# A change to a kernel

A Trainium2 kernel in Tile. Each change is traced through the code before it is run; then its result is given, and at the end why.

## The inputs

From the reference program:

~~~python
D_MODEL = 1024
BATCH = 1
SEQ = 256
DEPTH = 4
GRID_W = 64
CTX_LEN = 256
N_MIXERS = 3
D_FF = 4 * D_MODEL
RMS_EPS = 1e-6
ROPE_BASE = 10000.0
Q_BLOCK = 128
FOURIER_GROUPS = 4
DIFF_HEADS = D_MODEL // 128
DIFF_HEAD_DIM = D_MODEL // (2 * DIFF_HEADS)
DIFF_V_DIM = 2 * DIFF_HEAD_DIM
MLA_HEADS = 16
MLA_NOPE_DIM = 64
MLA_ROPE_DIM = 32
MLA_V_DIM = 64
MLA_Q_RANK = 256
MLA_KV_RANK = 128
MLA_DOWN = MLA_Q_RANK + MLA_KV_RANK + MLA_ROPE_DIM
N_FOURIER = (DEPTH + 2) // 3
N_DIFF = (DEPTH + 1) // 3
N_MLA = DEPTH // 3
DEPTH_2 = 1
N_META = 16
MIX_WIDTH = D_MODEL
POOL_WIDTH = MIX_WIDTH // 2
POOL_WINDOWS = (2, 4, 8, 16)
N_POOL_GROUPS = 4
POOL_GROUP = POOL_WIDTH // N_POOL_GROUPS
GLA_HEADS = 4
GLA_VDIM = MIX_WIDTH - POOL_WIDTH
GLA_HEAD_V = GLA_VDIM // GLA_HEADS
GLA_KDIM = GLA_VDIM // 2
GLA_HEAD_K = GLA_KDIM // GLA_HEADS
GATE_RANK = 16
GATE_NORMALIZER = 16.0
CHUNK = 64
N_GROUPS = 4
EXPERTS_PER_GROUP = 4
N_EXPERTS = N_GROUPS * EXPERTS_PER_GROUP
EPS = 1e-6
def setup_inputs(seed=0):
    out = dict(first_inputs(seed))
    for name, value in second_inputs(seed + 1).items():
        if name != "x":
            out[name + "_2"] = value
    return out
def setup_inputs(seed=0):
    import zlib
    import numpy as np
    out = dict(_drawn_inputs(seed))
    spreads = {}
    factors = {'diff_lambda_q1': 7.6,
     'diff_subln_g': 3.131,
     'mla_q_norm_g': 8.0,
     'mla_kv_norm_g': 8.0,
     'b_router_group_2': 21.829,
     'b_router_expert_2': 4.819}
    for name, (base, spread) in spreads.items():
        noise = np.random.default_rng([zlib.crc32(name.encode()), seed]).standard_normal(out[name].shape)
        drawn = base * np.exp(spread * noise) if base else spread * noise
        out[name] = __import__('jax').numpy.asarray(drawn.astype(out[name].dtype))
    for name, factor in factors.items():
        out[name] = (out[name] * factor).astype(out[name].dtype)
    return out
~~~

## The kernel

This version passes the check below. Parts that the changes do not touch are left out, as marked.

~~~python
import math
from collections import deque
from contextlib import ExitStack
from itertools import chain
import numpy as np
import concourse.bass as bass
import concourse.tile as tile
from concourse import mybir
from concourse.masks import make_identity
F32 = mybir.dt.float32
F32R = mybir.dt.float32r
I32 = mybir.dt.int32
# ... lines 13 to 16 left out
P = 128
D = 1024
NT = D // P
LAT = 256
TOK = 512
FF = 4096
EPS = 1e-6
UC = 1024
BANKS = {"a": 3, "b": 2, "w": 3}
HL_BUFS = 5
RAW_BUFS = 4
META = 16
# ... lines 29 to 35 left out
def _rows(w, kt):
    n = w.shape[1]
    return w.reshape(kt, P, n).transpose(1, 0, 2).reshape(P, kt * n)
# ... lines 39 to 107 left out
def second_units(u, mt):
# ... lines 109 to 114 left out
    for c in (0, 512):
        for q in range(4):
            u.append((UC, lambda i, c=c, q=q: _rows(i["w_out_2"][0][q * 256:(q + 1) * 256, c:c + 512], 2)))
    for e in range(16):
        for q in range(4):
            u.append((UC, lambda i, e=e, q=q: _rows(np.concatenate(
# ... lines 121 to 134 left out
def _tables():
# ... lines 136 to 140 left out
    s0 = sin[:, :P].copy()
    s0[:, 0] = 0
    c2 = np.concatenate([cos[:, :P], s0, nyq, np.zeros((256, P - 1))], axis=1)
    t["dft_ch"] = _rows(c2, 2).astype(np.float32)
    t["dft_seq"] = _rows(np.concatenate([cos, sin], axis=1), 2).astype(np.float32)
    t["dft_half"] = _rows(np.concatenate([cos[:, :P + 1], np.zeros((256, 1)), s0], axis=1), 2).astype(np.float32)
# ... lines 147 to 151 left out
    t["rope_diff"] = np.concatenate([np.tile(c, (2, 1)), np.tile(s, (2, 1))], axis=1)
    c, s = _rope(4, 32)
    t["rope_mla"] = np.concatenate([s, c, c, s])
    start = np.ones((P, SEQ2), np.float32)
    start[:, [0] + [e + 1 for e in CHUNK_ENDS[:-1]]] = 0
    t["chunk_start"] = start
    i = np.arange(P)
    causal = (i[:, None] <= i[None, :]) & (i[:, None] // 64 == i[None, :] // 64)
    t["iota"] = np.tile(np.arange(1, P + 1, dtype=np.float32)[None], (P, 1))
    t["upto"] = (i[:, None] <= i[None, :]).astype(np.float32)
    t["causal"] = causal.astype(np.int32)
    return t
# ... lines 164 to 170 stand in the diff
    a["g_mix"] = _cols(i["norm_mix_g"])
    a["g_mlp"] = _cols(i["norm_mlp_g"])
    a["g_last"] = _cols(np.stack([i["final_g"], i["norm_mix_w_2"][0]]))
    a["four_b"] = _cols(i["fourier_b"])
    lam = np.stack([i["diff_lambda_q1"][0], i["diff_lambda_q2"][0],
                    i["diff_lambda_k1"][0], i["diff_lambda_k2"][0]])
    a["lam"] = np.broadcast_to(lam[None], (P, 4, 64))
    a["subln"] = i["diff_subln_g"][0][:, None]
    a["g_q"] = _cols(i["mla_q_norm_g"][0])
    a["g_kv"] = _cols(i["mla_kv_norm_g"][0])
    a["meta"] = _rows(i["meta_tokens_2"].T, 8)
    a["gate_up"] = i["w_gate_up_2"][0]
# ... lines 183 to 188 left out
    a["router"] = _rows(np.concatenate([i["w_router_group_2"][0], i["w_router_expert_2"][0]], axis=1), 8)
    a["g_out"] = np.broadcast_to(i["final_norm_w_2"][None], (P, D))
    a["route_b"] = np.broadcast_to(rb[None], (P, 20))
    units = _weight_units(stages)
# ... lines 193 to 199 left out
class Weights:
    def __init__(s, b, widths):
# ... lines 202 to 204 left out
        s.raw, s.hl = {}, {}
# ... lines 206 to 209 left out
    def load(s):
        while s.loaded < len(s.widths) and s.loaded < s.done + RAW_BUFS + len(s.more):
            u = s.loaded
            k = (u - s.start) % (RAW_BUFS + len(s.more)) - RAW_BUFS
            if k < 0:
                s.raw[u] = s.b.fix.tile([P, UC], F32, name=f"raw{u}", tag="raw", bufs=RAW_BUFS)
            else:
                s.raw[u] = s.more[k]
            w = s.widths[u]
            step = 512 if s.more and u == s.start else w
            for c in range(0, w, step):
                s.b.nc.sync.dma_start(s.raw[u][:, c:c + step], s.b.a["ws"][bass.ds(s.rows[u], P), c:c + step])
            s.loaded += 1
    def piece(s):
# ... lines 224 to 226 left out
        if s.part == 0:
            s.hl[u] = tuple(s.b.fix.tile([P, UC], F32R, name=f"{n}{u}", tag=n, bufs=HL_BUFS)
# ... lines 229 to 232 left out
        hi, lo = s.hl[u]
        s.b.split(s.raw[u][:, c], hi[:, c], lo[:, c])
        s.part += 1
        if s.part * step >= w:
            s.part = 0
            s.done += 1
            del s.raw[u]
            s.load()
        return True
    def tick(s, n=3):
        for _ in range(n):
            if not s.piece():
                break
    def take(s):
# ... lines 247 to 250 left out
        return s.hl[u]
    def free(s, n=1):
        for _ in range(n):
            del s.hl[s.freed]
            s.freed += 1
class Builder:
    def __init__(s, ctx, tc, a, out, stages, dump):
        s.ctx, s.tc, s.nc, s.a, s.out, s.dump = ctx, tc, tc.nc, a, out, dump
        nc = s.nc
        s.fix = ctx.enter_context(tc.tile_pool(name="fix", bufs=1))
        s.ps = ctx.enter_context(tc.tile_pool(name="ps", bufs=1, space=PSUM))
        s.stages = stages
        s.cond = s.const("cond", [P, 8, 2])
        widths = [c for c, _ in _weight_units(stages)]
        s.w = Weights(s, widths[:len(widths) - EXPERT_UNITS] if 4 in stages else widths)
# ... lines 266 to 272 stand in the diff
        s.ident = s.fix.tile([P, P], F32, name="ident")
        make_identity(nc, s.ident)
        s.ones = s.fix.tile([P, 32], F32, name="ones")
        nc.vector.memset(s.ones, 1.0)
        t = s.fix.tile([P, TOK], F32, name="thirty", tag="tmp", bufs=4)
        nc.vector.memset(t, 1.0 / 32)
        s.thirty_r = s.fix.tile([P, P], F32R, name="thirty_r")
        nc.vector.tensor_copy(s.thirty_r, t[:, :P])
        s.eps = s.fix.tile([P, 1], F32, name="eps")
        nc.vector.memset(s.eps, EPS)
        s.hhi = s.fix.tile([P, NT, TOK + 2], F32R, name="hhi")
        s.hlo = s.fix.tile([P, NT, TOK + 2], F32R, name="hlo")
        s.scale, s.behind = None, []
# ... lines 286 to 291 left out
        s.modt, s.amod = {}, {}
        s.acc = {}
    def const(s, name, shape, pool=None, dt=F32):
        t = (pool or s.fix).tile(shape, dt, name=f"c_{name}")
        v = t
        if len(shape) == 3:
            v = t.rearrange("p a b -> p (a b)")
        src = s.a[name]
        if len(src.shape) == 3:
            src = src.rearrange("p a b -> p (a b)")
        s.nc.sync.dma_start(v, src)
        return t
    def bank(s, name, tag):
        return s.ps.tile([P, TOK], F32, name=name, tag=tag, bufs=BANKS[tag])
    def split(s, src, hi, lo):
        s.nc.scalar.copy(hi, src)
        return s.nc.vector.tensor_sub(lo, src, hi.bitcast(F32))
    def mm(s, out, terms, start=True, stop=True):
        n = len(terms)
        for i, (lh, ll, rh, rl) in enumerate(terms):
            f, l = start and i == 0, stop and i == n - 1
            s.nc.tensor.matmul(out, lh, rh, start=f, stop=False)
            s.nc.tensor.matmul(out, ll, rh, start=False, stop=False)
            last = s.nc.tensor.matmul(out, lh, rl, start=False, stop=l)
        return last
    def streams(s, n):
        return [(r, slice(r * LAT, (r + 1) * LAT)) for r in range(n // LAT)]
    def sq_acc(s, src, q=0):
        n = src.shape[-1]
        k, acc, last = s.acc.get(q, (0, None, None))
        tag, bufs = ("acc", 2) if k == 0 else ("sq", 3)
        new = s.fix.tile([P, SEQ2], F32, name="sq", tag=tag, bufs=bufs)[:, :n]
        s.nc.scalar.activation(new, src, AF.Square)
        if k == 0:
            acc = new
        elif k < NT - 1:
            s.added = s.nc.vector.tensor_add(acc, acc, new).ins
        else:
            last = new
        s.acc[q] = (k + 1, acc, last)
        if s.scale is not None:
            hi, lo, a = s.hhi[:, k, LAT:TOK], s.hlo[:, k, LAT:TOK], s.scale[:, k, 0:1]
            s.nc.scalar.activation(hi, src, AF.Copy, scale=a)
            s.behind.append((lo, src, a, hi.bitcast(F32)))
            if k < 5 or k > 5:
                with ExitStack() as ctx:
                    if k > 5:
                        ctx.enter_context(s.tc.issue_after(s.added))
                    for v in s.behind:
                        s.nc.vector.scalar_tensor_tensor(*v, op0=ALU.mult, op1=ALU.subtract)
                s.behind = []
    def col_rsqrt(s, accs, n, ch, name, tag="b"):
# ... lines 344 to 350 left out
        rs = s.fix.tile([P, 4], F32, name=f"rs_{name}", tag="rs", bufs=4)
# ... lines 352 to 356 left out
    def row_rsqrt(s, accs, n, ch, name, tag="b"):
        rs = s.col_rsqrt(accs, n, ch, name, tag)
# ... lines 359 to 364 left out
    def rsqrt(s, out, src, scale, eps=None):
        nc, (p, w) = s.nc, src.shape
        v = s.fix.tile([P, 16], F32, name="rsv", tag="rsv", bufs=4)[:p, :w]
        q = s.fix.tile([P, 16], F32, name="rsq", tag="rsq", bufs=4)[:p, :w]
        if eps is None:
            root = nc.scalar.activation(q, src, AF.Sqrt, bias=s.eps[:p], scale=scale)
            nc.vector.tensor_scalar(v, src, scale, EPS, op0=ALU.mult, op1=ALU.add)
        else:
            nc.vector.scalar_tensor_tensor(v, src, scale, eps, op0=ALU.mult, op1=ALU.add)
# ... lines 374 to 377 left out
        return root.ins, nc.vector.scalar_tensor_tensor(out, v, 1.5, q, op0=ALU.add, op1=ALU.mult).ins
    def rstd(s, n, name, q=0):
        _, acc, last = s.acc.pop(q)
        return s.row_rsqrt([acc, last], n, D, name)
    def norm_h(s, q, a, b, name):
# ... lines 383 to 385 left out
        for ct in range(NT):
            u = s.fix.tile([P, LAT], F32, name="u", tag="u", bufs=3)
            hi, lo = s.hhi[:, ct, c], s.hlo[:, ct, c]
            nc.vector.scalar_tensor_tensor(u, s.x[:, ct, c], a[:, ct, q:q + 1], r[:, :LAT], op0=ALU.mult, op1=ALU.mult)
            nc.scalar.activation(hi, u, AF.Identity, bias=b[:, ct, q:q + 1])
            nc.vector.scalar_tensor_tensor(lo, u, b[:, ct, q:q + 1], hi.bitcast(F32), op0=ALU.add, op1=ALU.subtract)
    def norm_mix(s, l):
        return lambda q: s.norm_h(q, s.amod[l][:, 0], s.modt[l][:, 0:8], f"mix{l}")
    def norm_mlp(s, l):
        return lambda q: s.norm_h(q, s.amod[l][:, 1], s.modt[l][:, 24:32], f"mlp{l}")
    def late_mix(s, l):
        b = s.fix.tile([P, NT, 2], F32, name="fb32", tag="fb32")
        s.fb = tuple(s.fix.tile([P, NT, 2], F32R, name=f"fb{q}", tag=f"fb{q}") for q in range(2))
        s.nc.vector.memset(b, 0.0)
        s.nc.vector.tensor_scalar(b[:, :, 0], s.modt[l][:, 0:8, 0], 16.0, None, op0=ALU.mult)
        s.split(b, *s.fb)
        s.scale = s.amod[l][:, 0]
        def after(q):
            _, acc, last = s.acc.pop(q)
            s.scale, s.late = None, s.col_rsqrt([acc, last], LAT, D, f"mix{l}{q}")
        return after
    def late_norm(s, l):
        b = s.modt[l][:, 24:32, 0:1].to_broadcast([P, NT, 2])
        s.split(b, s.hhi[:, :, TOK:], s.hlo[:, :, TOK:])
        s.scale = s.amod[l][:, 1]
        def after(q):
            s.scale, s.late = None, s.rstd(LAT, f"mlp{l}{q}", q)
        return after
    def mod_steps(s, l, pool, parts=((0, 1), (2, 3), (4, 5)), bufs=4):
        nc = s.nc
        raws, order = deque(), deque((c, kt) for part in parts for kt in range(NT) for c in part)
        def load():
            if order:
                c, kt = order.popleft()
                raws.append(pool.tile([P, UC], F32, name=f"mw{l}_{c}{kt}", tag="mraw", bufs=bufs))
                s.mod_dma = nc.sync.dma_start(raws[-1], s.a["mod_w"][l, kt * P:(kt + 1) * P, c * UC:(c + 1) * UC])
        s.mod_tiles(l)
        for _ in range(bufs):
            load()
        for part in parts:
            m = len(part)
            n = m * LAT
            ps = s.bank(f"mod{l}_{part[0]}", "a")
            for kt in range(NT):
                ws = [raws.popleft() for _ in part]
                for j in range(4):
                    nc.tensor.matmul(ps[32 * j:32 * j + 32, :n], s.csilu[:, 2 * kt:2 * kt + 32], ws[j * m // 4][:, j * n % UC:j * n % UC + n],
# ... lines 433 to 439 stand in the diff
            s.mod_rows(l, part[0], m, sb)
            yield
    def mod_tiles(s, l):
        if l not in s.modt:
            s.modt[l] = s.fix.tile([P, 48, 2], F32, name=f"modt{l}", tag="modt", bufs=3)
            s.amod[l] = s.fix.tile([P, 2, NT, 2], F32, name=f"amod{l}", tag="amod", bufs=3)
    def mod_rows(s, l, c, m, sb):
        nc = s.nc
        tp = s.bank(f"modtp{l}_{c}", "b")
        for q in range(2 * m):
            nc.tensor.transpose(tp[:, q * P:(q + 1) * P], sb[:, q * P:(q + 1) * P], s.ident)
        v = tp[:, :m * LAT].rearrange("p (q j x) -> p j q x", q=2 * m, j=4)
        ct = slice(8 * c, 8 * c + 8 * m)
        nc.vector.tensor_add(s.modt[l][:, ct].rearrange("p (j q) x -> p j q x", j=4), v[:, :, :, 0:2],
                             s.mod_b[:, l, ct].rearrange("p (j q) -> p j q", j=4).unsqueeze(3).to_broadcast([P, 4, 2 * m, 2]))
        for k, g in ((1, s.g_mix), (4, s.g_mlp)):
            if c <= k < c + m:
                nc.vector.scalar_tensor_tensor(s.amod[l][:, k // 4], s.modt[l][:, 8 * k:8 * k + 8], 1.0,
                                               g[:, l, :].unsqueeze(2).to_broadcast([P, NT, 2]), op0=ALU.add, op1=ALU.mult)
    def mod_sums(s, l, pool, cs=(0, 1, 2), bufs=4):
        nc = s.nc
        raws, order = deque(), deque((c, kt, z) for c in cs for kt in range(NT) for z in range(2))
        def load():
            if order:
                c, kt, z = order.popleft()
                raws.append(pool.tile([P, UC], F32, name=f"mw{l}_{c}{kt}{z}", tag="mraw", bufs=bufs))
                c0 = c * 2048 + z * UC
                nc.sync.dma_start(raws[-1], s.a["mod_w"][l, kt * P:(kt + 1) * P, c0:c0 + UC])
        s.mod_tiles(l)
        for _ in range(bufs):
            load()
        for c in cs:
            streams = range(2 if l == 1 or (l == 2 and c == 0) else 1)
            acc = [pool.tile([P, 2048], F32, name=f"macc{l}_{c}{r}", tag=f"macc{r}", bufs=1) for r in streams]
            for kt in range(NT):
                for z in range(2):
                    w = raws.popleft()
                    for r in streams:
                        a, k = acc[r][:, z * UC:(z + 1) * UC], s.csilu[:, 2 * kt + r:2 * kt + r + 1]
                        if kt == 0:
                            with s.tc.issue_after(s.anchors[0]):
                                nc.scalar.activation(a, w, AF.Copy, scale=k)
                        else:
                            for h in range(0, UC, MOD_STEP):
                                v = slice(h, h + MOD_STEP)
                                with s.tc.issue_after(s.anchors[1]):
                                    nc.vector.scalar_tensor_tensor(a[:, v], w[:, v], k, a[:, v], op0=ALU.mult, op1=ALU.add)
                    load()
                    yield
# ... lines 489 to 493 left out
            sb = s.fix.tile([P, TOK], F32, name=f"modsb{l}_{c}", tag="tmp", bufs=4)
            nc.scalar.copy(sb, ps)
            yield
            s.mod_rows(l, 2 * c, 2, sb)
            yield
    def residual(s, ct, ps, gates, streams, stats=True):
        for q, c in streams:
            s.nc.vector.scalar_tensor_tensor(s.x[:, ct, c], ps[:, c], gates[:, ct, q:q + 1], s.x[:, ct, c],
                                             op0=ALU.mult, op1=ALU.add)
            if stats:
                s.sq_acc(s.x[:, ct, c], q)
                if stats == "last":
                    s.gain_last(ct)
    def gain_last(s, ct):
        v, hi, lo = s.x[:, ct, LAT:], s.hhi[:, ct, META:SEQ2], s.hlo[:, ct, META:SEQ2]
        s.nc.scalar.activation(v, s.x[:, ct, :LAT], AF.Copy, scale=s.g_last[:, 0, ct:ct + 1])
        s.sq_acc(v, 1)
# ... lines 511 to 517 stand in the diff
            s.mm(ps[:, c], [(u[0][:, k * P:(k + 1) * P], u[1][:, k * P:(k + 1) * P], hi[:, k, c], lo[:, k, c])
                            for k in ks], start=0 in ks, stop=NT - 1 in ks)
        if head:
            us = [s.w.take() for _ in range(head)]
            pss = [s.bank(f"gk{m}", "wwwaa"[m]) for m in range(head)]
            cols = [slice(0, w)] if late or together or n == LAT else [c for _, c in streams]
            for c in cols:
                for k in range(NT):
                    for m in range(head):
                        part(pss[m], us[m], c, [k])
                        if c is cols[-1] and k == NT - 1:
# ... lines 529 to 534 stand in the diff
            u, ps = s.w.take(), s.bank(f"gk{m}", "w")
            part(ps, u, slice(0, w), range(NT))
            s.w.free()
            evac(m, ps, streams)
            s.w.tick()
        if tail:
            us = [s.w.take() for _ in range(tail)]
            for q, c in streams:
                for z, u in enumerate(us):
                    m = mts - tail + z
                    ps = s.bank(f"gk{m}_{q}", ("abb", "www")[q][z] if late else "wa"[q])
                    part(ps, u, c, range(NT))
                    if q == len(streams) - 1:
                        s.w.free()
                    evac(m, ps, [(q, c)])
                    if q == len(streams) - 1:
                        s.w.tick()
                if after:
                    after(q)
        elif after:
            after(0)
    def mlp(s, l, n, filler, after):
        nc = s.nc
        gates = s.modt[l][:, 40:48]
        streams = s.streams(n)
        with s.tc.tile_pool(name=f"mlp{l}", bufs=1) as ph:
            fill = filler(ph)
            hid = {}
            if n == LAT:
                rms = ph.tile([P, LAT], F32, name="rms")
                nc.vector.tensor_copy(rms, s.late[:, :LAT])
                src, w = [v[:, :, LAT:] for v in (s.hhi, s.hlo)], LAT + 2
            else:
                src = w = None
            def up(c):
                hid[c] = tuple(ph.tile([P, 4, n], F32R, name=f"hid{q}_{c}", tag=f"hid{q}", bufs=2)
                               for q in range(2))
                def evac(m, ps, _):
                    r = s.fix.tile([P, TOK], F32, name="relu", tag="tmp", bufs=4)
# ... lines 574 to 580 left out
                    q = s.fix.tile([P, TOK], F32, name="relu2", tag="tmp", bufs=4)
                    nc.scalar.activation(q[:, :n], r[:, :n], AF.Square)
                    s.anchors = nc.scalar.copy(hid[c][0][:, m], q[:, :n]).ins, nc.vector.tensor_sub(
                        hid[c][1][:, m], q[:, :n], hid[c][0][:, m].bitcast(F32)).ins
                    for _ in range(((1, 2, 0, 0)[l]) if c else 2 * (l == 0)):
                        next(fill, None)
                s.gemm_k8(n, evac, mts=4, head=(4 if n == LAT else 3) if c == 0 else 0, src=src, w=w)
            def part(ps, u, m, hl, c):
                s.mm(ps[:, c], [(u[0][:, k * 256 + m * P:][:, :P], u[1][:, k * 256 + m * P:][:, :P],
                                 hl[0][:, k, c], hl[1][:, k, c]) for k in range(4)])
            def down(c):
                hl = hid.pop(c)
                for z in range(4):
                    u = s.w.take()
                    for m in range(2):
                        ps = s.bank(f"dn{c}_{z}{m}", "a")
                        part(ps, u, m, hl, slice(0, n))
                        if m == 1:
                            s.w.free()
                        s.residual(2 * z + m, ps, gates, streams, stats=c == 7 and ("last" if l == 3 else True))
                        s.w.tick(0 if z > 0 and c == 7 and l == 2 else 2)
                    for _ in range((1, 1 + z % 2, 1, 0)[l]):
                        next(fill, None)
            def last_down(c):
                hl = hid.pop(c)
# ... lines 606 to 628 left out
            else:
                if l == 3:
                    s.meta_tokens()
                elif l + 1 in s.stages:
                    after = s.late_mix(l + 1)
# ... lines 634 to 638 left out
    def biased(s, gb, gates):
        def evac(ct, ps, streams):
# ... lines 641 to 646 left out
    def fourier_tables(s, ph):
        m1 = s.const("m1", [P, 3], ph)
        fb = s.const("four_b", [P, 2, NT], ph)
        tabs = []
        for name, w, u in (("dft_ch", 384, 258), ("dft_seq", 512, 512)):
            raw = ph.tile([P, 1024], F32, name=f"raw_{name}", tag="rawtab", bufs=1)
            s.nc.sync.dma_start(raw[:, :2 * w], s.a[name])
            tabs.append([ph.tile([P, 2, u], F32R, name=f"{name}{q}") for q in range(2)])
            s.split(raw[:, :2 * w].rearrange("p (k c) -> p k c", k=2)[:, :, :u], *tabs[-1])
        s.tables = m1, fb, *tabs
    def fourier(s, l, n, fill):
        nc, j = s.nc, l // 3
        modt = s.modt[l]
        with s.tc.tile_pool(name=f"four{l}", bufs=1) as ph:
            m1, fb, (chh, chl), (sqh, sql) = s.tables
            gb = ph.tile([P, NT, 2], F32, name="gb")
# ... lines 663 to 666 left out
            def stage1(g):
                hi = ph.tile([P, nt, 258], F32R, name=f"abh{g}", tag="abh", bufs=2)
                lo = ph.tile([P, nt, 258], F32R, name=f"abl{g}", tag="abl", bufs=2)
                ab[g] = (hi, lo)
                for t in range(nt):
                    ps = s.bank(f"s1_{g}{t}", "aaab"[(2 * g + t) % 4])
                    c, r = slice(LAT + t * P, LAT + (t + 1) * P), s.late[:, t:t + 1]
                    s.mm(ps[:, :258], [(s.hhi[:, 2 * g + k, c], s.hlo[:, 2 * g + k, c], chh[:, k], chl[:, k])
                                       for k in range(2)])
                    s.anchors = nc.scalar.activation(hi[:, t], ps[:, :258], AF.Copy, scale=r).ins, \
                        nc.vector.scalar_tensor_tensor(lo[:, t], ps[:, :258], r, hi[:, t].bitcast(F32),
                                                       op0=ALU.mult, op1=ALU.subtract).ins
                    next(fill, None)
            def stage2(g):
                hi, lo = ab.pop(g)
                pp, pq = s.bank(f"p{g}", "w"), s.bank(f"q{g}", "w")
                def shift(ps, f):
                    s.mm(ps, [(chh[:, k, f], chl[:, k, f], s.fb[0][:, 2 * g + k], s.fb[1][:, 2 * g + k])
                              for k in range(2)], start=False, stop=False)
                main = [(hi[:, t, 0:P], lo[:, t, 0:P], sqh[:, t, 0:256], sql[:, t, 0:256]) for t in range(2)]
                s.mm(pp[:, :n], main[:1], stop=False)
                shift(pp[:, 0:2], slice(0, P))
                s.mm(pp[:, :n], main[1:], start=False)
                main = [(hi[:, t, P:256], lo[:, t, P:256], sqh[:, t, 256:512], sql[:, t, 256:512]) for t in range(2)]
                s.mm(pq[:, :n], main[:1], stop=False)
                s.mm(pq[0:1, :n], [(hi[:, t, 256:257], lo[:, t, 256:257], sqh[:, t, 0:256], sql[:, t, 0:256])
                                   for t in range(2)], start=False, stop=False)
                shift(pq[0:1, 0:2], slice(256, 257))
                s.mm(pq[:, :n], main[1:], start=False)
                sp = ph.tile([P, n], F32, name="sp", tag="sp", bufs=1)
                sq = ph.tile([P, n], F32, name="sq2", tag="sq2", bufs=1)
                nc.scalar.copy(sp, pp[:, :n])
                nc.scalar.copy(sq, pq[:, :n])
                for k, (src, sc, other) in enumerate(((sq, 1, pp), (sp, 0, pq))):
                    f = s.fix.tile([P, TOK], F32, name="f", tag="tmp", bufs=4)
                    nc.vector.scalar_tensor_tensor(f[:, :n], src, m1[:, sc:sc + 1], other[:, :n],
                                                   op0=ALU.mult, op1=ALU.add)
                    s.split(f[:, :n], fhi[:, 2 * g + k], flo[:, 2 * g + k])
            stage1(0)
            for g in range(4):
                if g + 1 < 4:
                    stage1(g + 1)
                stage2(g)
                with s.tc.issue_after(s.anchors[0]), s.tc.issue_after(s.anchors[1]):
                    s.w.tick()
            for _ in fill:
                pass
            nc.vector.tensor_mul(gb, modt[:, 16:24, :], fb[:, j, :].unsqueeze(2).to_broadcast([P, NT, 2]))
            s.gemm_k8(n, s.biased(gb, modt[:, 16:24]), src=(fhi, flo), after=s.late_norm(l))
    def fourier_first(s):
        nc = s.nc
# ... lines 718 to 792 stand in the diff
                cosr = [[Fm[z][:, 2 * g + k, :, 0:H + 1] for z in range(2)] for k in range(2)]
                s.mm(vp, [(ch[0][:, k, 0:P], ch[1][:, k, 0:P], *cosr[k]) for k in range(2)])
                for k in range(2):
                    for z in range(2):
                        nc.tensor.matmul(vq, ch[0][:, k, 2 * P:3 * P], cosr[k][z], start=k + z == 0, stop=False)
                last = s.mm(vq[:, :, 0:P], [(ch[0][:, k, P:2 * P], ch[1][:, k, P:2 * P], Fm[0][:, 2 * g + k, :, H + 1:],
# ... lines 799 to 805 stand in the diff
                nc.scalar.copy(rp[:, :, 0:P - 1], vp[:, :, P - 1:0:-1])
                nc.scalar.activation(rsp[:, :, 0:P - 1], vp[:, :, P - 1:0:-1], AF.Copy, scale=m1[:, 0:1])
                on_act = nc.scalar.copy(rq[:, :, 0:P - 1], vq[:, :, P - 1:0:-1]).ins
                fa, fb_ = (s.fix.tile([P, 2, LAT], F32, name=n, tag="tmp", bufs=4) for n in ("fa", "fb"))
                stt = nc.vector.scalar_tensor_tensor
                m = slice(0, P - 1)
                stt(fa[:, :, 0:H], sq, m1[:, 1:2], vp, op0=ALU.mult, op1=ALU.add)
                nc.vector.tensor_add(fb_[:, :, 0:H], sp, vq)
                stt(fa[:, :, H:], rq[:, :, m], m1[:, 0:1], rp[:, :, m], op0=ALU.mult, op1=ALU.add)
                on_dve = stt(fb_[:, :, H:], rq[:, :, m], m1[:, 2:3], rsp[:, :, m], op0=ALU.mult, op1=ALU.add).ins
                for k, v in enumerate((fa, fb_)):
# ... lines 817 to 834 stand in the diff
            pass
        modt = s.modt[l]
        with s.tc.tile_pool(name="diff", bufs=1) as ph:
            rope = s.const("rope_diff", [P, 2 * LAT], ph)
            subg = s.const("subln", [P, 1], ph)
            lamv = s.const("lam", [P, 4, 64], ph)
            nc.vector.tensor_mul(lamv[:, 0:2], lamv[:, 0:2], lamv[:, 2:4])
            lam = ph.tile([P, 4], F32, name="lam")
            nc.vector.reduce_sum(lam[:, 0:2], lamv[:, 0:2], axis=AX.X)
            nc.scalar.activation(lam[:, 0:2], lam[:, 0:2], AF.Exp)
            nc.vector.tensor_sub(lam[:, 2:3], lam[:, 1:2], lam[:, 0:1])
            nc.vector.tensor_scalar(lam[:, 2:3], lam[:, 2:3], -LAM_INIT, None, op0=ALU.add)
# ... lines 847 to 852 left out
            scale = 64 ** -0.5
# ... lines 854 to 859 left out
            def project_first():
                us = [s.w.take() for _ in range(2)]
                pss = [s.bank(f"pj0{q}", "w") for q in range(2)]
                for q, c in s.streams(TOK):
                    for k in range(NT):
                        for (wh, wl), ps in zip(us, pss):
                            s.mm(ps[:, c], [(wh[:, k * P:(k + 1) * P], wl[:, k * P:(k + 1) * P], s.hhi[:, k, c],
                                             s.hlo[:, k, c])], start=k == 0, stop=k == NT - 1)
                s.w.free(2)
                return pss
            def project(h, which, ps=None):
                if ps is None:
                    wh, wl = s.w.take()
                    ps = s.bank(f"pj{h}{which}", "w")
                    s.mm(ps, [(wh[:, k * P:(k + 1) * P], wl[:, k * P:(k + 1) * P], s.hhi[:, k, :TOK], s.hlo[:, k, :TOK])
                              for k in range(NT)])
                    s.w.free()
                r = s.fix.tile([P, TOK], F32, name="pr", tag="tmp", bufs=4)
                if which == 0:
                    nc.scalar.activation(r, ps, AF.Copy, scale=scale)
                else:
                    nc.scalar.copy(r, ps)
# ... lines 882 to 889 left out
                else:
                    lo = small[h % 2]
                    qk[h, 1] = hi, lo
                for m, (a, b) in enumerate((halves, halves[::-1])):
                    nc.scalar.copy(hi[a, m], r[a])
                    nc.vector.tensor_sub(lo[a, m] if which else hi[b, m], r[a], hi[a, m].bitcast(F32))
                    if which:
                        nc.scalar.copy(hi[b, m], r[a])
# ... lines 898 to 914 left out
            def softmax(h, qt):
# ... lines 916 to 921 left out
                for m in range(2):
# ... lines 923 to 930 left out
                    for z in range(nq):
                        nc.scalar.activation(e[m][:, z], v[:, z], AF.Exp, bias=st[:, 0, m, z:z + 1],
                                             accum_out=st[:, 1, m, z:z + 1])
# ... lines 934 to 951 left out
            def turn(h, qt):
# ... lines 953 to 956 left out
                hi, lo = pt[h, key]
                p = pp.pop((h, qt))
                tp = s.bank(f"tp{h}{qt}", "b")
# ... lines 960 to 978 left out
            def rnorm(heads):
                ss = s.bank(f"ss{heads[0]}", "b")
# ... lines 981 to 1015 left out
            def split(h):
                s.split(o[:, h], s.hhi[:, h, :TOK], s.hlo[:, h, :TOK])
# ... lines 1018 to 1045 left out
            s.gemm_k8(n, lambda ct, ps, streams: s.residual(ct, ps, modt[:, 16:24], streams), head=5, tail=3,
                      after=s.norm_mlp(l), late=True)
    def mla(s, l, n, fill):
        nc = s.nc
        for _ in fill:
            pass
        modt = s.modt[l]
        with s.tc.tile_pool(name="mla", bufs=1) as ph:
# ... lines 1054 to 1056 left out
            scale = 96 ** -0.5
# ... lines 1058 to 1131 left out
            def key(h):
# ... lines 1133 to 1136 left out
                for z in range(2):
                    hi, lo = keys[h // 2 % 2][z]
# ... lines 1139 to 1165 left out
            def turn(h, qt):
# ... lines 1167 to 1169 left out
                tp = s.bank(f"tp{h}{qt}", "b")
# ... lines 1171 to 1175 left out
            def pv(h):
# ... lines 1177 to 1186 left out
                rs = ph.tile([P, 2, 2], F32, name="rsum", tag="rsum", bufs=2)
# ... lines 1188 to 1210 left out
    def second(s):
        nc = s.nc
        with s.tc.tile_pool(name="tail", bufs=1) as tl:
# ... lines 1214 to 1217 left out
            rs = tl.tile([P, 2], F32, name="rs_ffn")
            with s.tc.tile_pool(name="second", bufs=1) as ph:
                state = s.mix_second(ph, h, g, rs)
            with s.tc.tile_pool(name="moe", bufs=1) as mo:
                s.ffn_second(mo, h, rs, *state)
    def meta_tokens(s):
        nc = s.nc
        meta = s.fix.tile([P, TOK], F32, name="meta", tag="tmp", bufs=4)
        sq = meta[:, 2 * P:3 * P].rearrange("p (c t) -> p c t", c=NT)
# ... lines 1227 to 1236 left out
    def mix_second(s, ph, h, g, r_ffn):
# ... lines 1238 to 1248 left out
        rs = s.fix.tile([P, 4], F32, name="rs_mix2", tag="rs", bufs=4)
# ... lines 1250 to 1253 left out
        root, _ = s.rsqrt(rs[:, 2:4], v[:, 0:2], 1.0 / D)
# ... lines 1255 to 1261 left out
        def turned():
            for t in range(2):
                for z in range(2):
                    tp = s.bank(f"ht{t}{z}", "b")
# ... lines 1266 to 1269 left out
        with s.tc.tile_pool(name="mixers", bufs=1) as mx:
            s.mixers(mx, turned)
        return s.out_second(h, g, r_ffn)
    def out_second(s, h, g, rs):
        nc = s.nc
        n = [[v[:, 4 * t:4 * t + 4, LAT:TOK] for v in (s.hhi, s.hlo)] for t in range(2)]
        ss = s.fix.tile([P, 4], F32, name="ss", tag="rs", bufs=4)
        nT = {}
        def finish(t, z, ps):
            c = slice(z * 512, (z + 1) * 512)
            nc.vector.tensor_add(h[t][:, c], h[t][:, c], ps)
            tp = s.bank(f"nT{t}{z}", "b")
# ... lines 1282 to 1332 left out
    def ffn_second(s, mo, h, rs, lg, n, later):
# ... lines 1334 to 1337 left out
        ss = mo.tile([P, 4], F32, name="ss_out")
# ... lines 1339 to 1353 left out
    def mixers(s, mx, turned):
# ... lines 1355 to 1357 left out
        gb = s.const("gate_b", [P, 2], mx)
# ... lines 1359 to 1367 left out
        ps = s.bank("glr", "w")
# ... lines 1369 to 1378 left out
        def gates():
# ... lines 1380 to 1413 left out
        def turn(src, j, dst, dstm):
            c = slice(j * P, (j + 1) * P)
            tp = s.bank(f"t2_{j}", "b")
# ... lines 1417 to 1452 left out
        kt = new([P, 2, LAT], "kt")
# ... lines 1454 to 1486 left out
        for q, (rows, src, vals) in enumerate(((slice(0, 16), kem, vm), (slice(0, 64), ket[:, 0], v[:, 0]),
                                               (slice(64, P), ket[:, 0], v[:, 0]), (slice(0, 64), ket[:, 1], v[:, 1]))):
# ... lines 1489 to 1513 left out
        ss = s.bank("ss2", "b")
# ... lines 1515 to 1529 left out
            t = s.fix.tile([P, TOK], F32, name="py", tag="tmp", bufs=4)
# ... lines 1531 to 1534 left out
        for h in range(4):
            ps = tile8(12 + h)
            nc.vector.tensor_mul(silu[:, h], ps[:, x], s.rx)
            last = nc.scalar.activation(silu[:, h], silu[:, h], AF.Silu).ins
# ... lines 1539 to 1551 left out
        nc.vector.tensor_tensor(sel, val, mx.unsqueeze(2).to_broadcast([P, n, 4]), op=ALU.is_equal)
# ... lines 1553 to 1555 left out
        nc.vector.tensor_tensor(sel, sel, top.unsqueeze(2).to_broadcast([P, n, 4]), op=ALU.is_equal)
    def route(s, mo, lg_ps, rs, later):
# ... lines 1558 to 1579 left out
        ps = s.bank("rank", "b")
# ... lines 1581 to 1586 left out
        nc.vector.scalar_tensor_tensor(t4[0:1, 0], size[0:1], most[0:1], group_row, op0=ALU.is_equal, op1=ALU.mult,
                                       accum_out=t4[0:1, 1, 0:1])
# ... lines 1589 to 1627 left out
    def slots(s, mo, gs, gl, el, mx, place, ps, upto, ones, iota, rs):
# ... lines 1629 to 1661 left out
        tmp, slot, in0, big = new([2, 4], "rtmp"), new([2, 3], "slot"), new([2, 4], "in0"), new([2, 1], "big")
# ... lines 1663 to 1674 left out
    def experts(s, mo, perm, comb, large, rs, n, h):
# ... lines 1676 to 1690 left out
        def slots():
# ... lines 1692 to 1697 left out
            for z in range(2):
                tp = s.bank(f"back{z}", "b")
# ... lines 1700 to 1703 left out
        def up(e):
            pss = [s.bank(f"gu{e}{b}", "w") for b in blocks(e)]
            for q in range(4):
                u = w.take()
                for b, ps in zip(blocks(e), pss):
                    src, sl = tokens(b)
# ... lines 1710 to 1713 left out
            for b, ps in zip(blocks(e), pss):
                a = s.fix.tile([P, LAT], F32, name="sg", tag="u", bufs=3)
                last = nc.scalar.activation(a, ps[:, :LAT], AF.Silu, scale=rs[:, b:b + 1] if e < 4 else cw[:, b - 2, 4:5])
# ... lines 1717 to 1721 left out
                tp = s.bank(f"hT{e}{b}", "b")
# ... lines 1723 to 1726 left out
        def down(e):
# ... lines 1728 to 1730 left out
            def product(b, z, k, u):
                hi, lo = hid[e, b]
# ... lines 1733 to 1774 left out
    def run(s):
        nc, st = s.nc, s.stages
        none = lambda ph: iter(())
        if st[0] > 0:
# ... lines 1779 to 1783 left out
            after = s.late_mix(3) if st[0] == 3 else s.norm_mix(st[0])
# ... lines 1785 to 1794 left out
        for k, l in enumerate(st):
# ... lines 1796 to 1809 left out
            filler, after = none, lambda q: None
            if nxt < 4:
                filler, after = (lambda ph, nxt=nxt: s.mod_sums(nxt, ph)), s.norm_mix(nxt)
# ... lines 1813 to 1822 left out
def build(tc, a, out, stages=ALL, dump=False):
# ... lines 1824 to 1836 left out
~~~

## The check

Each version is built for the chip and then run in the instruction-level simulator with its race detector on. The run must end, and the outputs must be finite and agree with the reference within bounds. A version can fail by a data race, a semaphore race, a deadlock, NaN or inf, wrong values, a read of memory that it has not written, or a refusal by the build. The simulator fills memory that was never written with NaN and refuses most reads of bytes that still belong to an earlier tile. Tile gives a tile its slot at its first write; tiles of one tag take their slots in the order in which the code first writes them, while other ready work may be reordered; a deadlock over slots is found when the kernel is built.

## Change 1, to the kernel above

~~~diff
--- before.py
+++ after.py
@@ -164,7 +164,8 @@
 def prepare(i, stages=ALL):
     a = dict(_tables())
     x = np.concatenate([i["x"][0], i["ctx"][0]], axis=0)
-    a["x0"] = _rows(x if stages[0] == 0 else x.T, x.shape[0] // P if stages[0] == 0 else NT)
+    a["x0"] = _rows(x, x.shape[0] // P)
+    a["x0T"] = _rows(x.T, NT)
     a["cond"] = _cols(np.stack([i["c"][0], i["c_ctx"]])).transpose(0, 2, 1)
     a["mod_w"] = i["mod_w"]
     a["mod_b"] = _cols(i["mod_b"])
@@ -266,7 +267,7 @@
         s.x = s.fix.tile([P, NT, TOK], F32, name="x")
         if stages[0] > 0:
             for ct in range(NT):
-                nc.sync.dma_start(s.x[:, ct, :], a["x0"][:, ct * TOK:(ct + 1) * TOK])
+                nc.sync.dma_start(s.x[:, ct, :], a["x0T"][:, ct * TOK:(ct + 1) * TOK])
         if stages[0] > 0:
             for n, shape in (("mod_b", [P, 4, 48]), ("g_mix", [P, 4, NT]), ("g_mlp", [P, 4, NT]), ("g_last", [P, 2, NT])):
                 setattr(s, n, s.const(n, shape))
@@ -433,7 +434,8 @@
                                      start=kt == 0, stop=kt == NT - 1, skip_group_check=True)
                 for _ in part:
                     load()
-                yield
+                if m == 2 or kt % 2:
+                    yield
             sb = s.fix.tile([P, TOK], F32, name=f"modsb{l}_{part[0]}", tag="tmp", bufs=4)
             nc.scalar.copy(sb[:, :n], ps[:, :n])
             yield
@@ -511,7 +513,7 @@
         g = s.g_last[:, 1, ct:ct + 1]
         s.nc.scalar.activation(hi, v, AF.Copy, scale=g)
         s.nc.vector.scalar_tensor_tensor(lo, v, g, hi.bitcast(F32), op0=ALU.mult, op1=ALU.subtract)
-    def gemm_k8(s, n, evac, mts=8, head=3, tail=0, src=None, after=None, late=False, together=False, w=None):
+    def gemm_k8(s, n, evac, mts=8, head=3, tail=0, src=None, after=None, late=False, together=False, w=None, each=None):
         hi, lo = src or (s.hhi, s.hlo)
         streams, w = s.streams(n), w or n
         def part(ps, u, c, ks):
@@ -529,6 +531,8 @@
                             s.w.free()
                             evac(m, pss[m], streams)
                             s.w.tick()
+                    if each and k < NT - 1:
+                        each()
         if n == LAT:
             tail = 0
         for m in range(head, mts - tail):
@@ -718,75 +722,85 @@
         H = P + 1
         with s.tc.tile_pool(name="first", bufs=1) as ph:
             xt = ph.tile([P, 4, D], F32, name="xt", tag="big")
+            raws = {}
+            def raw(name, w):
+                raws[name] = ph.tile([P, 768], F32, name=f"raw_{name}", tag="rawtab", bufs=2)[:, :w]
+                nc.sync.dma_start(raws[name], s.a[name])
+            tabs = {}
+            def table(name, w):
+                tabs[name] = hl = [ph.tile([P, w], F32R, name=f"{name}{q}") for q in range(2)]
+                s.split(raws[name], *hl)
+                return [v.rearrange("p (k c) -> p k c", k=2) for v in hl]
             for q in range(4):
                 nc.sync.dma_start(xt[:, q], s.a["x0"][:, q * D:(q + 1) * D])
-            tabs = {}
-            for name, w in (("dft_half", 516), ("dft_ch", 768)):
-                raw = ph.tile([P, 768], F32, name=f"raw_{name}", tag="rawtab")[:, :w]
-                nc.sync.dma_start(raw, s.a[name])
-                tabs[name] = hl = [ph.tile([P, w], F32R, name=f"{name}{q}") for q in range(2)]
-                s.split(raw, *hl)
-            half, ch = ([v.rearrange("p (k c) -> p k c", k=2) for v in tabs[n]] for n in ("dft_half", "dft_ch"))
+                if q == 1:
+                    raw("dft_half", 516)
+            fill = s.mod_steps(0, ph, ((1,), (0,), (2,), (3, 4)), bufs=7)
+            next(fill)
+            s.mod_b = s.const("mod_b", [P, 4, 48])
+            s.g_mix = s.const("g_mix", [P, 4, NT])
+            raw("dft_ch", 768)
             m1 = s.const("m1", [P, 3], ph)
             fb = s.const("four_b", [P, 2, NT], ph)
-            s.mod_b = s.const("mod_b", [P, 4, 48])
-            s.g_mix = s.const("g_mix", [P, 4, NT])
             s.g_mlp = s.const("g_mlp", [P, 4, NT])
             s.g_last = s.const("g_last", [P, 2, NT])
-            fill = s.mod_steps(0, ph, ((0, 1), (2,), (3, 4)))
-            next(fill)
             ss = ph.tile([P, 4], F32, name="ss")
             rs = ph.tile([P, 4], F32, name="rs0")
+            half = None
             for t in range(4):
-                for z in range(2):
-                    q = s.fix.tile([P, TOK], F32, name="sq", tag="tmp", bufs=4)
-                    nc.scalar.activation(q, xt[:, t, z * TOK:(z + 1) * TOK], AF.Square,
-                                         accum_out=(ss if z == 0 else rs)[:, t:t + 1])
-                nc.vector.tensor_add(ss[:, t:t + 1], ss[:, t:t + 1], rs[:, t:t + 1])
+                q = s.x[:, 2 * t:2 * t + 2].rearrange("p a b -> p (a b)")
                 if t % 2 == 0:
+                    nc.scalar.activation(q, xt[:, t], AF.Square, accum_out=ss[:, t:t + 1])
                     continue
+                nc.vector.scalar_tensor_tensor(q, xt[:, t], 1.0, xt[:, t], op0=ALU.mult, op1=ALU.mult,
+                                               accum_out=ss[:, t:t + 1])
                 c = slice(t - 1, t + 1)
                 s.rsqrt(rs[:, c], ss[:, c], 1.0 / D)
                 for u in (t - 1, t):
-                    for z in range(2):
-                        c = slice(z * TOK, (z + 1) * TOK)
-                        q = s.fix.tile([P, TOK], F32, name="xn", tag="tmp", bufs=4)
-                        nc.vector.tensor_scalar(q, xt[:, u, c], rs[:, u:u + 1], None, op0=ALU.mult)
-                        s.split(q, s.hhi[:, 2 * u + z, :TOK], s.hlo[:, 2 * u + z, :TOK])
-            for ct in range(NT):
-                tp = s.bank(f"xT{ct}", "b")
-                for t in range(4):
-                    nc.tensor.transpose(tp[:, t * P:(t + 1) * P], xt[:, t, ct * P:(ct + 1) * P], s.ident)
-                nc.vector.tensor_copy(s.x[:, ct], tp)
+                    v = xt[:, u].rearrange("p (z c) -> p z c", z=2)
+                    hi, lo = (h[:, 2 * u:2 * u + 2, :TOK] for h in (s.hhi, s.hlo))
+                    nc.scalar.activation(hi, v, AF.Copy, scale=rs[:, u:u + 1])
+                    nc.vector.scalar_tensor_tensor(lo, v, rs[:, u:u + 1], hi.bitcast(F32), op0=ALU.mult,
+                                                   op1=ALU.subtract)
+                    if half is None:
+                        half = table("dft_half", 516)
             W = 258
             F = ph.tile([P, NT, 2, W], F32, name="F", tag="big")
+            modt = s.modt[0]
+            for i in range(2 * NT):
+                r, ct = divmod(i, NT)
+                z, c = ct // 4, slice(ct % 4 * P, (ct % 4 + 1) * P)
+                ps = s.bank(f"sd{ct}{r}", "w")
+                s.mm(ps[:, :W], [(s.hhi[:, 4 * r + 2 * t + z, c], s.hlo[:, 4 * r + 2 * t + z, c], half[0][:, t],
+                                  half[1][:, t]) for t in range(2)])
+                nc.scalar.copy(F[:, ct, r], ps[:, :W])
+                if i % 2:
+                    next(fill)
+                if i == 7:
+                    next(fill)
+                if i == 9:
+                    with s.tc.issue_after(s.mod_dma.ins):
+                        s.w.load()
+                if i == 7:
+                    ch = table("dft_ch", 768)
+            Fm = [ph.tile([P, NT, 2, W], F32R, name=f"Fm{z}") for z in range(2)]
             for ct in range(NT):
-                z, c = ct // 4, slice(ct % 4 * P, (ct % 4 + 1) * P)
                 for r in range(2):
-                    ps = s.bank(f"sd{ct}{r}", "w")
-                    s.mm(ps[:, :W], [(s.hhi[:, 4 * r + 2 * t + z, c], s.hlo[:, 4 * r + 2 * t + z, c], half[0][:, t],
-                                      half[1][:, t]) for t in range(2)])
-                    nc.scalar.copy(F[:, ct, r], ps[:, :W])
+                    hi, lo, v = (t[:, ct, r, 1:] for t in (*Fm, F))
+                    a = s.amod[0][:, 0, ct, r:r + 1]
+                    nc.scalar.activation(hi, v, AF.Copy, scale=a)
+                    nc.vector.scalar_tensor_tensor(lo, v, a, hi.bitcast(F32), op0=ALU.mult, op1=ALU.subtract)
+            for _ in range(2):
                 next(fill)
-            next(fill)
-            with s.tc.issue_after(s.mod_dma.ins):
-                s.w.load()
-            modt = s.modt[0]
-            Fm = [ph.tile([P, NT, 2, W], F32R, name=f"Fm{z}") for z in range(2)]
             b16 = ph.tile([P, NT, 2], F32, name="b16")
             nc.vector.tensor_scalar(b16, modt[:, 0:8], 16.0, None, op0=ALU.mult)
             c0 = ph.tile([P, NT, 2], F32, name="c0")
             nc.vector.tensor_mul(c0, F[:, :, :, 0], s.amod[0][:, 0])
             nc.vector.tensor_add(c0, c0, b16)
             s.split(c0, Fm[0][:, :, :, 0], Fm[1][:, :, :, 0])
-            for ct in range(NT):
-                for r in range(2):
-                    hi, lo, v = (t[:, ct, r, 1:] for t in (*Fm, F))
-                    a = s.amod[0][:, 0, ct, r:r + 1]
-                    nc.scalar.activation(hi, v, AF.Copy, scale=a)
-                    nc.vector.scalar_tensor_tensor(lo, v, a, hi.bitcast(F32), op0=ALU.mult, op1=ALU.subtract)
-                if ct < 4:
-                    next(fill)
+            with s.tc.issue_after(s.mod_dma.ins):
+                for ct in range(NT):
+                    nc.sync.dma_start(s.x[:, ct], s.a["x0T"][:, ct * TOK:(ct + 1) * TOK])
             for g in range(4):
                 pp, pq = s.bank(f"p{g}", "wb"[g % 2]), s.bank(f"q{g}", "wb"[g % 2])
                 vp, vq = (v[:, 0:2 * (H + 1)].rearrange("p (r k) -> p r k", r=2) for v in (pp, pq))
@@ -799,7 +813,7 @@
                                       Fm[1][:, 2 * g + k, :, H + 1:]) for k in range(2)], start=False)
                 vp, vq = vp[:, :, 0:H], vq[:, :, 0:H]
                 sp, sq = (ph.tile([P, 2, H], F32, name=n, tag=n) for n in ("sp", "sq0"))
-                rpq = ph.tile([P, 3, 2, H], F32, name="rpq", tag="rawtab")
+                rpq = ph.tile([P, 3, 2, H], F32, name="rpq", tag="rawtab", bufs=2)
                 rp, rq, rsp = rpq[:, 0], rpq[:, 1], rpq[:, 2]
                 nc.scalar.activation(sp, vp, AF.Copy, scale=m1[:, 0:1])
                 nc.scalar.copy(sq, vq)
@@ -817,18 +831,19 @@
                     s.split(v.rearrange("p r k -> p (r k)"), s.hhi[:, 2 * g + k, :TOK], s.hlo[:, 2 * g + k, :TOK])
                 with s.tc.issue_after(on_act), s.tc.issue_after(on_dve):
                     s.w.tick([1, 2, 2, 2][g])
-                with s.tc.issue_after(last.ins):
-                    for _ in range([1, 1, 2, 2][g]):
-                        next(fill)
             gb = ph.tile([P, NT, 2], F32, name="gb")
-            nc.vector.tensor_mul(gb, modt[:, 16:24, :], fb[:, 0, :].unsqueeze(2).to_broadcast([P, NT, 2]))
             biased = s.biased(gb, modt[:, 16:24])
             def evac(*a):
                 biased(*a)
                 for _ in range(2 if a[0] < 2 else 1):
                     next(fill, None)
+            gates = iter(range(NT))
+            def each():
+                next(fill)
+                if next(gates) == 5:
+                    nc.vector.tensor_mul(gb, modt[:, 16:24, :], fb[:, 0, :].unsqueeze(2).to_broadcast([P, NT, 2]))
             s.warm_sqrt()
-            s.gemm_k8(TOK, evac, tail=3, after=s.norm_mlp(0), together=True)
+            s.gemm_k8(TOK, evac, tail=3, after=s.norm_mlp(0), together=True, each=each)
     def diff(s, l, n, fill):
         nc = s.nc
         for _ in fill:
~~~

### Trace

**Step 1, the hunks.**
- `prepare`: `a["x0"]` always holds token rows, and a new `a["x0T"]` holds the transposed form [128, 8·512].
- `Builder.__init__`: the late-start path loads `x0T`.
- `mod_steps`: one-column parts (m=1) yield every second kt.
- `gemm_k8`: a new `each` callback runs in the head loop.
- `fourier_first`: `rawtab` goes to 2 slots and `mraw` to 7. The parts become `((1,),(0,),(2,),(3,4))`. `s.x` becomes scratch for squares and is later filled by DMA. The normalised split is written straight from `xt`. Stage order and `next(fill)` counts change.
- `rpq` gets `bufs=2`, and `gb` is computed inside `each`.

**Step 2, `x0` and `x0T`.** `x.T` is [1024, 512], and `_rows(x.T, NT)` gives [128, 4096]. Slice `ct*TOK:(ct+1)*TOK` is channel block ct, which is what the removed transposes of `xt` put in `s.x[:, ct]`. Both names are made in `prepare` before use, so this closes.

**Step 3, does the generator reach each row before its reader?** An m=1 part yields at kt 1, 3, 5 and 7, after the copy, and after `mod_rows`, which is 6. The m=2 part yields 8+2=10. The total is 28.

- Next 1 comes before the constants and covers kt 0 and 1 of part (1,).
- In the i loop, i=1, 3, 5 give nexts 2–4. i=7 gives 5 and 6. i=9, 11, 13, 15 give 7–10.
- Next 6 runs `mod_rows(0, 1, ...)`, which writes `amod[0][:, 0]`. The `Fm` scaling that reads it comes later. `s.mod_b` and `s.g_mix` are set before next 6.
- `for _ in range(2): next(fill)` gives 11 and 12. Number 12 runs `mod_rows` for part 0, and `b16` then reads `modt[:, 0:8]`.

In `gemm_k8`, `together` makes one column slice, so `each` runs for k=0..6, giving nexts 13–19. The sixth call has `next(gates) == 5` and is next 18, which is `mod_rows` for part 2. `gb` then reads `modt[:, 16:24]`, and the first evac at k=7 follows it.

Evacs 0, 1, 2 take 2+2+1 and reach 24. Evacs 3 and 4 reach 26, and tail evacs 5 and 6 at q=0 reach 28. Next 28 writes rows 24–39, and `after(0)` reads 24:32 only after evac 7. The bare `next(fill)` never passes 19, so nothing stops early. All readers come after their writers.

**Step 4, raw queue.** `order` holds 8+8+8+16=40 entries. Seven are loaded first. Each m=1 kt pops one and loads one, and the last part pops two and loads two. The eighth load reuses the slot of kt 0, whose matmuls the code issues before it. In code order, later constants on the sync queue come behind loads 8 and 9, which need only `csilu` and the first DMAs. No cycle appears.

**Step 5, squares in `s.x`.** `s.x[:, 2*t:2*t+2]` is 1024 contiguous floats, matching `xt[:, t]`. Even t uses ACT with `accum_out`. Odd t uses a DVE product with both inputs on all 128 partitions, so the start quadrants agree. `ss[:, t-1:t+1]` is full before `s.rsqrt(rs[:, c], ...)`. The DMAs from `x0T` overwrite `s.x` later, and Tile tracks that write-after-write. No reader of `s.x` stands between. The residual reads DMA data.

**Step 6, split from `xt`.** `v` is [P,2,512], and `hi`/`lo` are `hhi[:, 2u:2u+2, :512]`, so block 2u+z holds half z as before. At (u=0) `table("dft_half", 516)` gives views [P,2,258], and `ch` gives [P,2,384]. The slice `2*P:3*P` ends at 384. `F` takes the `big` slot after the last reader of `xt`. Column 0 of `Fm` is written after columns 1.., both before the g loop. These shapes agree.

**Step 7, PSUM.** Parts use tag "a" (3), `mod_rows` uses "b" (2), and the head uses three "w" banks. During `each` the open "w" groups are separate tiles from the "a" group. The "b" tile waits only for evacuations of g=3, already issued. No bank is shared.

**Step 8, is there SBUF space for `bufs=7`?** Bytes per partition of the printed `fix` tiles:
- raw 4·4096=16384.
- Weight hi/lo 2·5·4096=40960.
- x 16384.
- hhi/hlo 2·8·514·4=32896.
- tmp 4·2048=8192.
- u 3072.
- acc 2·272·4=2176 and sq 3264.
- ident, ones, thirty_r 1152.
- modt 1152 and amod 384.
- mod_b 768.
- Other g tables 320.

These come to 127104, before about 1 KiB of small tiles.

The pool `first`:
- big: `F` is 8·2·258·4=16512.
- rawtab 2·3096=6192.
- dft_half pair 2·2064=4128.
- dft_ch pair 6144.
- mraw 7·4096=28672.
- Fm pair 33024.
- sp and sq0 2064.

These come to 96736.

The sum is 223840. The Trainium skill's SBUF page gives 224 KiB active per partition and about 208 KiB usable after the 16 KiB DMA scratch: 212992. The sum passes that by 10848, with unseen tiles still to add. The old version had three fewer mraw slots (12288) and one fewer rawtab slot (3096), so 208456, which fits. The removed "sq"/"xn" tiles were on the shared `tmp` tag and free nothing.

Can slots overlap? `mraw` is live into the gemm, and `Fm`, `F` and the weight buffers are separate tags of open pools, so no printed line shares them. If the scratch were not reserved, 229376 would hold the sum with about 5.4 KiB left before unseen tiles. The printed lines do not show such a setting.

**Step 9, weighing.** Dataflow, generator counts, slot order and banks all close. The one open fault is space: the printed tiles exceed the stated usable size by over 10 KiB, which would be met at build, before any run. The doubt is whether this build reserves the scratch. The forecast is a refusal for space, with a substantial chance of a pass if the full 224 KiB is available.

Verdict before the run: the build refuses it (chance of passing: 47 in 100).

### Result

The version passed the check. It also gave the right result on a Trainium2 chip.

## Why change 1 passed

A near version read memory that it had not written, or went out of bounds:

~~~text
RuntimeError: Attempt to read data for sbuf tensor modt0_95 (id: 19) accessed memory that's uninitialized
~~~

From that version to this one:

~~~diff
--- before.py
+++ after.py
@@ -833,5 +833,4 @@
                     s.w.tick([1, 2, 2, 2][g])
             gb = ph.tile([P, NT, 2], F32, name="gb")
-            nc.vector.tensor_mul(gb, modt[:, 16:24, :], fb[:, 0, :].unsqueeze(2).to_broadcast([P, NT, 2]))
             biased = s.biased(gb, modt[:, 16:24])
             def evac(*a):
@@ -839,6 +838,11 @@
                 for _ in range(2 if a[0] < 2 else 1):
                     next(fill, None)
+            gates = iter(range(NT))
+            def each():
+                next(fill)
+                if next(gates) == 5:
+                    nc.vector.tensor_mul(gb, modt[:, 16:24, :], fb[:, 0, :].unsqueeze(2).to_broadcast([P, NT, 2]))
             s.warm_sqrt()
-            s.gemm_k8(TOK, evac, tail=3, after=s.norm_mlp(0), together=True, each=lambda: next(fill))
+            s.gemm_k8(TOK, evac, tail=3, after=s.norm_mlp(0), together=True, each=each)
     def diff(s, l, n, fill):
         nc = s.nc
~~~

The easiest place to break is `gb`, which reads `modt[:, 16:24]`. Those columns are written only by `mod_rows` for part `(2,)`, inside the generator `fill`.

Each one-column part takes six calls: four at odd `kt`, one after the copy, and one that runs `mod_rows`. Parts `(1,)` and `(0,)` therefore end at calls 6 and 12, and 12 is where the code stands before `gemm_k8`. `each` runs once per `k` from 0 to 6, giving calls 13 to 19. On its sixth run it makes call 18, which writes the columns. `if next(gates) == 5:` then lets the `tensor_mul` be issued in that same run, before any evac reads `gb`. The margin is exact, because a 4 in place of 5 would read after call 17 only (not run).

The near version issued the `tensor_mul` before `gemm_k8`, after call 12. `modt[:, 16:24]` had no writer yet, and the message names `modt0_95` as uninitialized.

The deciding rule comes from code and message: Tile by itself orders a read only after writes already issued, so a read issued before the first write of what it reads finds memory that its tile has not written.

The trace in hindsight. Step 8 went wrong. It took the SBUF page's "about 208 KiB usable" as the builder's limit, and Step 9 then said "the printed tiles exceed the stated usable size by over 10 KiB".

The sum recounts to 223840 bytes, but the version built, so the limit applied here lies above 212992. The build and the page's usable figure disagree, while the page's 224 KiB active, 229376 bytes, holds the sum with 5536 to spare. Whether the scratch is carved out in this build was assumed. No printed line sets that limit, so the sum alone could not support a refusal. The old total of 208456 fits both limits and did not settle it either.

Step 3 had already closed the real risk correctly, with call 18 before `gb`. Its other counts, 24, 26 and 28, recount the same. No second fault was named.

To carry over. When a change moves work into a generator, count its calls up to each reader of what it writes, including the call that runs the write itself. A space sum between the usable and the active SBUF size does not by itself show a refusal.
